# A change to a kernel

A Trainium2 kernel in raw Bass. Each change is traced through the code before it is run; then its result is given, and at the end why.

## The inputs

From the reference program:

~~~python
D_MODEL = 1024
BATCH = 1
SEQ = 128
DEPTH = 2
DEC_BATCH = 1
DEC_SEQ = 512
PAST_LEN = 256
GRID_W = 64
D_MIX = D_MODEL
N_DIFF_HEADS = 4
DIFF_HEAD_DIM = 64
DIFF_V_DIM = 2 * DIFF_HEAD_DIM
D_DIFF_QK = N_DIFF_HEADS * 2 * DIFF_HEAD_DIM
D_DIFF = N_DIFF_HEADS * DIFF_V_DIM
N_MLA_HEADS = 4
MLA_NOPE_DIM = 64
MLA_ROPE_DIM = 32
MLA_V_DIM = 128
Q_LORA = 256
KV_LORA = 128
D_MLA = N_MLA_HEADS * MLA_V_DIM
D_IN_PROJ = 2 * D_DIFF_QK + D_DIFF + Q_LORA + KV_LORA + MLA_ROPE_DIM
D_FF = 2816
N_EXPERTS = 8
TOP_K = 2
D_FF_EXPERT = 1408
N_DENSE = (DEPTH + 1) // 2
N_MOE = DEPTH // 2
ROPE_THETA = 10000.0
RMS_EPS = 1e-6
Q_BLOCK = 128
kernel_name = "hymba_diffmla_diffusion_step"
~~~

The reference program's inputs, by name, type and shape:

~~~text
x_prompt: float32 [1, 128, 1024]
x_sample: float32 [1, 512, 1024]
cache_diff_k: float32 [1, 2, 256, 4, 128]
cache_diff_v: float32 [1, 2, 256, 4, 128]
cache_mla_ckv: float32 [1, 2, 256, 128]
cache_mla_krope: float32 [1, 2, 256, 32]
c: float32 [1, 1024]
c_ctx: float32 [1024]
w_ada: float32 [2, 1024, 6144]
b_ada: float32 [2, 6144]
norm_mix_g: float32 [2, 1024]
norm_ffn_g: float32 [2, 1024]
w_in: float32 [2, 1024, 1952]
mla_q_norm_g: float32 [2, 256]
mla_kv_norm_g: float32 [2, 128]
w_uq: float32 [2, 256, 384]
w_uk: float32 [2, 128, 256]
w_uv: float32 [2, 128, 512]
diff_lq1: float32 [2, 64]
diff_lk1: float32 [2, 64]
diff_lq2: float32 [2, 64]
diff_lk2: float32 [2, 64]
diff_subln_g: float32 [2, 128]
w_o: float32 [2, 1024, 1024]
w_gate: float32 [1, 1024, 2816]
w_up: float32 [1, 1024, 2816]
w_down: float32 [1, 2816, 1024]
router: float32 [1, 1024, 8]
moe_w_gate: float32 [1, 8, 1024, 1408]
moe_w_up: float32 [1, 8, 1024, 1408]
moe_w_down: float32 [1, 8, 1408, 1024]
final_norm_g: float32 [1024]
~~~

## The kernel

This version passes the check below. Parts that the changes do not touch are left out, as marked.

~~~python
import math
from contextlib import ExitStack
import numpy as np
import concourse.bass as bass
from concourse import mybir
P = 128
D_MODEL, KC = 1024, 8
N_LAT, N_PROMPT = 512, 128
T = N_LAT + N_PROMPT
TX = T + 2
TT = T // P
PAST = 256
# ... lines 13 to 20 left out
NE, D_FFE, FCE = 8, 1408, 11
SLOTS = 17
# ... lines 23 to 32 left out
TH = T // 2
# ... lines 34 to 39 left out
DCH = 512
# ... lines 41 to 50 left out
EPIECE_AT = {p[:3]: n for n, p in enumerate(EPIECES)}
# ... lines 52 to 86 left out
def weight_pieces():
# ... lines 88 to 90 left out
    for l in range(DEPTH):
# ... lines 92 to 97 left out
        if l == 0:
            for half, js in enumerate(FF_HALF):
# ... lines 100 to 103 left out
PIECES = weight_pieces()
PIECE_AT = {p: n for n, p in enumerate(PIECES)}
EARLY = 7
WARM = 9
SQ_LAYER = [("mix", k) for k in range(8)] + [("lora", k) for k in range(3)] \
# ... lines 109 to 114 left out
def plan():
# ... lines 116 to 130 left out
    for l in range(DEPTH):
# ... lines 132 to 135 left out
        for g in range(3):
            m(("lora", l, g), "lora_scaled" if l else "lora_ready", g + 1)
# ... lines 138 to 168 left out
        if l == 0:
            x(("norm", l, "ffn"), "var_ready", 4 * l + 4)
            for half, js in enumerate(FF_HALF):
# ... lines 172 to 193 left out
MAIN, AUX, MAIN_FREED, AUX_FREED = plan()
NO_PRODUCT = {n for label, n in MAIN.items() if label[0] in ("left out", "prompt_scores", "ada0", "kr")}
NOT_COUNTED = {n for label, n in AUX.items() if label[0] in ("ada0", "logits") or label[-1] in ("ckv", "cq")}
def products(label):
    n = MAIN[label]
    return 1 + next(k for k in range(n) if n - 1 - k not in NO_PRODUCT)
# ... lines 200 to 202 left out
def sub_pieces():
    subs, labels = [], []
    n_first = 0
    def add(label, piece, ks, cs, group, sem="main_done"):
        labels.append(label)
        value = {"main_done": MAIN, "aux_done": AUX}[sem][group] + 1 if sem != "down_first" else group
        subs.append((piece, ks, cs, (sem, value)))
    for l in range(DEPTH):
        add(("lora", l, 0), ("in", l, 1792, 128), (0, KC), (0, P), ("lora", l, 0))
        for g in (1, 2):
            add(("lora", l, g), ("in", l, 1536, 256), (0, KC), ((g - 1) * P, g * P), ("lora", l, g))
# ... lines 214 to 217 left out
        for half in range(2):
# ... lines 219 to 223 left out
        if l == 0:
            for half, js in enumerate(FF_HALF):
# ... lines 226 to 233 left out
    return subs, {label: n for n, label in enumerate(labels)}
SUBS, SUB_AT = sub_pieces()
OWN_SLOT = {("lora", 0, 0): SUBS_KEPT, ("lora", 0, 1): SUBS_KEPT + 1, ("lora", 1, 0): SUBS_KEPT + 6}
# ... lines 237 to 240 left out
    for label in SUB_AT:
# ... lines 242 to 249 left out
def piece_freed(n):
    if PIECES[n][0] == "ada":
        return "w_used", 4 * sum(p[0] == "ada" for p in PIECES[:n + 1])
    return "t_split", max(q for q, sub in enumerate(SUBS) if sub[0] == PIECES[n]) + 1
# ... lines 254 to 256 left out
M_LAST = {tt: n for n, (tt, _) in enumerate(M_ITEMS)}
# ... lines 258 to 266 left out
def build(nc, d):
# ... lines 268 to 285 left out
    with ctx:
# ... lines 287 to 289 left out
        def sem(name):
            sems[name] = ctx.enter_context(nc.semaphore(name))
            return sems[name]
# ... lines 293 to 305 left out
        ident, ones, before = sb("ident", [P, P]), sb("ones", [P, P]), sb("before", [P, P])
        small = sb("small", [P, 64 + 5 + SLOTS + 32])
        tri8 = small[:, 0:64].rearrange("p (a b) -> p a b", a=8)
        steps = small[:, 64:69]
        slot_rows = small[:, 69:69 + SLOTS]
        group_sum = small[:, 69 + SLOTS:101 + SLOTS]
# ... lines 312 to 334 left out
        HT = KC * TX
# ... lines 336 to 379 left out
        h_lo = split_at("h_lo", [P, KC, TX], -HT)
        h_hi = split_at("h_hi", [P, KC, TX], h_split_at)
# ... lines 382 to 422 left out
        assert xg_at + HT <= HT + ATT + 1024 and small_at + 2 * D_MODEL <= tok_at
        assert tok_at + TT * D_MODEL <= HT + sub_at
        onehot = rb[:].rearrange("p (t n) -> p t n", t=TT)
        token_rstd, router32 = rv[:, 11], cond32[:, :, 0:NE]
        w_hi = zsplit("w_hi", [P, SPLITS, PIECE_F])
        w_lo = zsplit("w_lo", [P, SPLITS, PIECE_F])
        xs_at = at[0]
        xs_hi, xs_lo = zsplit("xs_hi", [P, KC, P]), zsplit("xs_lo", [P, KC, P])
        ea_hi, ea_lo = zsplit("ea_hi", [P, FCE, P]), zsplit("ea_lo", [P, FCE, P])
        xs = zcut(D_MODEL)
        eact = zcut(D_FFE)
        esil = zcut(2 * 512, "p (s n) -> p s n", s=2)
        ybuf = zcut(D_MODEL)
        fin_row = zcut(D_MODEL)
        assert at[0] <= HT + AR
        picked = mraw_f32[:, 0:2 * TT * D_MODEL].rearrange("p (t c n) -> p t c n", t=TT, c=2)
        gate_row = [in_cos[:, c * D_MODEL:(c + 1) * D_MODEL] for c in range(2)]
        iota_row, hot_part, hot = sq[:, 0, 0:P], sq[:, 0, P:2 * P], sq[:, 1].rearrange("p (t n) -> p t n", t=TT)
        hot_t = rb[:]
        def x_tok(t):
            return x_t[:, :, t * P:(t + 1) * P]
        def as_blocks(row):
            return row.rearrange("p (k n) -> p k n", k=KC)
        ps = ctx.enter_context(nc.psum_tensor("ps", [P, 8 * 512], f32))
        def pair(n):
            return ps[:, 1024 * n:1024 * n + T]
        def main_pair(label):
            return pair(MAIN[label] % 3)
        AUXP = pair(3)
        def halves(ap):
            return ap.rearrange("p (c n) -> p c n", c=2)[:, :, 0:TH]
# ... lines 454 to 460 stand in the diff
        ones_ready = sem("ones_ready")
        layer_w_in, cache_k_in, cache_v_in, cache_c_in = ([sem(f"{n}{l}") for l in range(DEPTH)] for n in
                                                          ("layer_w_in", "cache_k_in", "cache_v_in", "cache_c_in"))
        kr_copied, kr_summed, kr_done, uq_out = (sem(n) for n in ("kr_copied", "kr_summed", "kr_done", "uq_out"))
        main_done, aux_done = sem("main_done"), sem("aux_done")
        cond_ready, lam_exp, lam_prod_ready, mod_ready = sem("cond_ready"), sem("lam_exp"), sem("lam_prod_ready"), sem("mod_ready")
        mod_late, mod_rows, mods_in = sem("mod_late"), sem("mod_rows"), [sem(f"mods_in{i}") for i in range(2)]
        ada_rows, late_rows, groups_done = sem("ada_rows"), sem("late_rows"), sem("groups_done")
        gain_ready = sem("gain_ready")
        sums_turned = sem("sums_turned")
        sq_ready, sq_used, acc_ready = sem("sq_ready"), sem("sq_used"), sem("acc_ready")
        var_ready, std_ready, xn_ready, h_ready = sem("var_ready"), sem("std_ready"), sem("xn_ready"), sem("h_ready")
        head_sq, hvar_ready, hstd_ready, tok_normed = (sem(n) for n in ("head_sq", "hvar_ready", "hstd_ready", "tok_normed"))
        lora_ready, raw_ready, rot_used, rope_done = (sem(n) for n in ("lora_ready", "raw_ready", "rot_used", "rope_done"))
        lat_normed, prompt_q = sem("lat_normed"), sem("prompt_q")
        vd_ready, km_ready, vm_ready, vm_early, kr_spread = (sem(n) for n in ("vd_ready", "km_ready", "vm_ready", "vm_early", "kr_spread"))
        scores_done, max_ready, exp_done, p_ready = (sem(n) for n in ("scores_done", "max_ready", "exp_done", "p_ready"))
        tr_done, pt_ready, pv_done, pv_evac, inv_ready = (sem(n) for n in ("tr_done", "pt_ready", "pv_done", "pv_evac", "inv_ready"))
        o_turned, o_hi, o_split = sem("o_turned"), sem("o_hi"), sem("o_split")
        mid_bank = sem("mid_bank")
        x_upd = sem("x_upd")
        silu_ready, hid_product, hid_hi_ready, hid_ready = (sem(n) for n in ("silu_ready", "hid_product", "hid_hi_ready", "hid_ready"))
        lora_scaled = sem("lora_scaled")
        gate_scaled, up_scaled, shift_hi, shift_split = (sem(n) for n in ("gate_scaled", "up_scaled", "shift_hi", "shift_split"))
        t_hi, t_split, down_first = sem("t_hi"), sem("t_split"), sem("down_first")
        h_hi_ready, h_split = sem("h_hi_ready"), sem("h_split")
        norm_sums, norm_rstd = sem("norm_sums"), sem("norm_rstd")
        lg_ready, lmax_ready, lexp_ready, sel_ready, rank_ready, rows_ready = (sem(n) for n in ("lg_ready", "lmax_ready", "lexp_ready", "sel_ready", "rank_ready", "rows_ready"))
        htok_scaled, htok_ready = sem("htok_scaled"), sem("htok_ready")
        no_tokens, tokens_out, tokens_in, rows_out = (sem(n) for n in ("no_tokens", "tokens_out", "tokens_in", "rows_out"))
        shift_rows_moved = sem("shift_rows_moved")
# ... lines 492 to 520 left out
        rotary_in = (const_in, 16 * 6), (const_in, 16 * (6 + len(TABLES)))
# ... lines 522 to 530 left out
        def sub_raw(q):
            piece, (k0, k1), (c0, c1), _ = SUBS[q]
            n = PIECE_AT[piece]
            w = P if piece[0] == "down" else (piece[3] if piece[0] == "in" else 256)
            kk = len(FF_HALF[piece[1]]) if piece[0] == "down" else KC
# ... lines 536 to 545 left out
        def map_step(i):
            return 768 if i < D_LAT else 512
        def score_at(f, i):
            return (1024 if f else 1536) * (i % 2)
        assert score_at(0, D_LAT) == 1024 * (MAIN[("prompt_scores", 0)] % 3) == 1024 * (MAIN[("prompt_scores", 1)] % 3)
        def turned_at(f, i=0):
            return 3072 if f == 0 else 0 if i == N_ITEMS - 1 else 2048
        def values_at(f, lat, i=0):
            return turned_at(f, i) + 768 if lat else ADA_AT
        def item(f, i):
            qt, h = (D_ITEMS, M_ITEMS)[f][i]
            return qt, range(HEADS) if h is None else (h,), qt < TT - 1
        def stats(f, i, c):
            qt, heads, _ = item(f, i)
            return stat[:, HEADS * qt + heads[0]:HEADS * qt + heads[-1] + 1, c]
        O_AT, ADA_AT = 3072, 3584
        def small_weights_in(eng, l):
            eng.dma_start(wkr, w_in[l, :, :, 1920:1952]).then_inc(layer_w_in[l], 16)
            eng.dma_start(wuq, d["w_uq"][l].rearrange("(k p) n -> p k n", p=P)).then_inc(layer_w_in[l], 16)
            eng.dma_start(wuk, d["w_uk"][l]).then_inc(layer_w_in[l], 16)
            eng.dma_start(wuv, d["w_uv"][l]).then_inc(layer_w_in[l], 16)
        def caches_in(eng, l):
            eng.dma_start(ckv_t[:, 0:PAST], d["cache_ckv"][l]).then_inc(cache_c_in[l], 16)
            eng.dma_start(kr_t[NOPE:MQK, 0:PAST], d["cache_kr"][l]).then_inc(cache_c_in[l], 16)
            eng.dma_start(k_t[:, :, 0:PAST], d["cache_k"][l]).then_inc(cache_k_in[l], 16)
            eng.dma_start(v_n[:, 0:2, :], d["cache_v"][l]).then_inc(cache_v_in[l], 16)
        block = ctx.enter_context(nc.Block())
        @block.sync
        def _(sp):
            sp.dma_start(cond[:], d["cond"]).then_inc(cond_gates, 16)
            sp.dma_start(vecs[:], d["vecs"]).then_inc(vec_in, 16)
# ... lines 577 to 584 stand in the diff
                if n >= EARLY + RING:
                    wait_named(sp, piece_freed(n - RING))
                if kind[0] == "ada":
                    c, h = 512 * (kind[2] // 2), 4 * (kind[2] % 2)
                    sp.dma_start(slot.rearrange("p (k n) -> p k n", k=4), w_ada[kind[1]][:, h:h + 4, c:c + 512]).then_inc(arrival, 16)
                    return
                if kind[0] == "in":
                    src, c, w, kk = w_in[kind[1]], kind[2], kind[3], KC
                elif kind[0] == "o":
                    src, c, w, kk = w_o[kind[1]], kind[2] * 256, 256, KC
                elif kind[0] in ("gate", "up"):
                    src, c, w, kk = (w_gate if kind[0] == "gate" else w_up)[0], kind[1] * 256, 256, KC
                else:
                    js = FF_HALF[kind[1]]
                    src, c, w, kk = w_down[0, :, js[0]:js[-1] + 1, :], kind[2] * P, P, len(js)
                dst = slot[:, 0:kk * w].rearrange("p (k n) -> p k n", k=kk)
                sp.dma_start(dst, src[:, :, c:c + w]).then_inc(arrival, 16)
            def constants_in():
# ... lines 603 to 611 stand in the diff
                    sp.wait_ge(cond_ready, 2)
                    for c in range(2):
                        sp.dma_start(silu_rows[c], silu[:, c]).then_inc(vec_in, 16)
                if n == PIECE_AT["down", 1, 3]:
                    sp.wait_ge(mod_rows, 2 * len(MODS))
                    for dst, name in TABLES:
                        sp.dma_start(dst[:], d[name]).then_inc(const_in, 16)
                piece(n)
            def expert(s):
                return sp.value_load(slot_i[0:1, bass.ds(s, 1)], min_val=0, max_val=NE - 1)
            def expert_piece(e, n):
                u, c, k0, k1 = EPIECES[n]
                if u == "down":
                    src = m_down[:, bass.ds(e * FCE + k0, k1 - k0), DCH * c:DCH * (c + 1)]
                else:
                    src = (m_up if u == "up" else m_gate)[:, bass.ds(e * KC + k0, k1 - k0), CHUNKS[c][0]:CHUNKS[c][1]]
                dst = mraw[:, n % MRING, 0:piece_size(n)].rearrange("p (k n) -> p k n", k=k1 - k0)
                sp.dma_start(dst, src).then_inc(m_arrived[n % MRING], 16)
            sp.wait_ge(mod_rows, 2 * len(MODS))
            for c in range(2):
                sp.dma_start(gate_rows[c].rearrange("(k p) -> p k", p=P), mod[:, 1, 40:48, c], allow_slow_non_contiguous=True).then_inc(cond_gates, 16)
            for c in range(2):
                sp.dma_start(shift_rows[c].rearrange("(k p) -> p k", p=P), mod[:, 1, 24:32, c], allow_slow_non_contiguous=True).then_inc(shift_rows_moved, 16)
            sp.wait_ge(shift_rows_moved, 32)
            sp.wait_ge(pv_evac, items_before(DEPTH, 0))
            sp.wait_ge(kv_out, 16 * 4 * DEPTH)
            for c in range(2):
                sp.dma_start(shift_row[c], shift_rows[c].partition_broadcast(P)).then_inc(shift_rows_moved, 16)
            sp.wait_ge(rope_done, 9 * DEPTH)
            sp.wait_ge(cond_gates, 48)
            for c in range(2):
# ... lines 643 to 676 left out
        def _(pool):
# ... lines 678 to 686 left out
            pool.wait_ge(t_split, SUB_AT[("lora", 0, 0)] + 1)
# ... lines 688 to 704 left out
            for l in range(DEPTH):
                if l:
                    modulation_weights_in()
                    pool.wait_ge(main_done, MAIN[("lora", l, 0)] + 1)
                    small_weights_in(pool, l)
                    pool.wait_ge(main_done, MAIN[("lora", l, 2)] + 1)
# ... lines 711 to 790 left out
        def _(act):
            act.wait_ge(cond_gates, 16)
# ... lines 793 to 812 left out
            def modulate(n, l, which, split=True, ks=range(KC)):
                for k in ks:
                    act.wait_ge(xn_ready, 8 * n + k + 1)
                    s0 = 0 if which == 0 else 24
                    for c, (a, b) in enumerate(((0, N_LAT), (N_LAT, T))):
# ... lines 818 to 821 left out
                    if split:
                        act.wait_ge(h_ready, 8 * n + k + 1)
                        nc.scalar.activation(h_hi[:, k, 0:T], h_t[:, k, :], ACT.Copy).then_inc(h_hi_ready, 1)
# ... lines 825 to 844 left out
            for l in range(DEPTH):
                q = SUB_AT[("lora", l, 0)]
# ... lines 847 to 868 left out
                def low_rank_shifted(g):
                    act.wait_ge(lora_scaled, g + 1)
                    for c, (a, b) in enumerate(((0, N_LAT), (N_LAT, T))):
# ... lines 872 to 874 left out
                def low_rank_square(g):
                    act.wait_ge(lora_ready, 3 * l + g + 1)
                    square(l, "lora", g, lora_raw[:, g, :])
# ... lines 878 to 881 left out
                for g in range(0 if l else 3):
                    src = main_halves(("lora", l, g))
                    act.wait_ge(main_done, MAIN[("lora", l, g)] + 1)
                    if g < 2:
                        square(l, "lora", g, src, halves)
# ... lines 887 to 923 left out
                def attention(f, between, ahead=lambda i: None):
                    base = items_before(l, f)
                    def exps(i):
# ... lines 927 to 936 left out
                        for n, h in enumerate(heads):
# ... lines 938 to 944 left out
                    def values_out(i):
# ... lines 946 to 959 left out
                        for n, h in enumerate(heads):
# ... lines 961 to 1005 left out
                def modulation_rows_in():
                    if l == 0:
                        act.wait_ge(aux_done, AUX[("uv tail", l)] + 1)
                        act.wait_ge(vec_in, 64)
                        act.dma_start(cond_rows.rearrange("p c s n -> p (c s n)"),
                                      silu_rows.rearrange("c p k -> (c p k)").partition_broadcast(P)).then_inc(vec_in, 16)
                def turned_hi(f, tt, n):
                    act.wait_ge(o_turned, N_TURN * l + n + 1)
                    nc.scalar.activation(h_hi[:, 4 * f:4 * f + 4, tt * P:(tt + 1) * P],
# ... lines 1015 to 1024 left out
                for k in range(KC):
# ... lines 1026 to 1036 left out
                    if l:
                        if k == 0:
                            act.wait_ge(gain_ready, 5 + KC - GAINS_EARLY)
                        for c, (a, b) in enumerate(((0, N_LAT), (N_LAT, T))):
# ... lines 1041 to 1046 left out
                    if l == 0:
                        if k == 0 or k >= GAINS_EARLY:
                            act.wait_ge(gain_ready, 3 + max(0, k - GAINS_EARLY + 1))
                        for c, (a, b) in enumerate(((0, N_LAT), (N_LAT, T))):
                            ins = nc.scalar.activation(f_hi[:, k, a:b], x_t[:, k, a:b], ACT.Copy, scale=gain[:, 0, 1, k, c:c + 1])
                        ins.then_inc(h_hi_ready, 1)
# ... lines 1053 to 1058 left out
                if l == 0:
                    for half, js in enumerate(FF_HALF):
                        for j in js:
                            act.wait_ge(gate_scaled, j + 1)
                            for c, (a, b) in enumerate(((0, N_LAT), (N_LAT, T))):
# ... lines 1064 to 1075 left out
                        for d_ in range(KC):
# ... lines 1077 to 1079 left out
                            if half:
# ... lines 1081 to 1084 left out
                                for c, (a, b) in enumerate(((0, N_LAT), (N_LAT, T))):
                                    ins = nc.scalar.activation(f_hi[:, d_, a:b], x_t[:, d_, a:b], ACT.Copy, scale=gain[:, 1, 0, d_, c:c + 1])
                                ins.then_inc(h_hi_ready, 1)
# ... lines 1088 to 1090 left out
            nc.scalar.activation(logits_t[:, 0:TH], ps[:, 3072:3072 + TH], ACT.Copy)
            nc.scalar.activation(logits_t[:, TH:TX], ps[:, 3584:3584 + TX - TH], ACT.Copy).then_inc(logits_out, 1)
# ... lines 1093 to 1104 left out
            nc.scalar.activation(ps[:, 2048:3072].rearrange("p (k n) -> p k n", k=KC), ident[:].unsqueeze(1).to_broadcast([P, KC, P]),
# ... lines 1106 to 1200 left out
        def _(dve):
# ... lines 1202 to 1206 left out
            dve.wait_ge(vec_in, 32)
# ... lines 1208 to 1242 left out
            def norm(n, l, v, aux_label, split=None, beside=lambda k: None):
# ... lines 1244 to 1247 left out
                for k in range(KC + 2):
# ... lines 1249 to 1252 left out
                    beside(k)
            def first_norm():
# ... lines 1255 to 1272 left out
                q = SUB_AT[("lora", 0, 0)]
# ... lines 1274 to 1303 left out
            def low_part(k, split):
                dve.wait_ge(h_hi_ready, split + k + 1)
                nc.vector.tensor_tensor(h_lo[:, k, 0:T], h_t[:, k, :], h_hi[:, k, 0:T].bitcast(f32),
                                        ALU.subtract).then_inc(h_split, 1)
# ... lines 1308 to 1350 left out
            def residual(l, label, d_, g0):
                dve.wait_ge(main_done, MAIN[label] + 1)
                o = 1024 * (MAIN[label] % 3)
                for a, b, bank, c in ((0, TH, 0, 0), (TH, N_LAT, 1, 0), (N_LAT, T, 1, 1)):
                    src = ps[:, o + 512 * bank + a - TH * bank:o + 512 * bank + b - TH * bank]
# ... lines 1356 to 1358 left out
            for l in range(DEPTH):
# ... lines 1360 to 1363 left out
                q = SUB_AT[("lora", l, 0)]
                def low_rank_scaled(g):
                    m = MAIN[("lora", 1, g)]
                    dve.wait_ge(main_done, m + 1)
                    nc.vector.tensor_tensor(halves(lora_raw[:, g, :]), main_halves(("lora", 1, g)), halves(rb[:]), ALU.mult)
                    o = 1024 * (m % 3) + 512 + TH
# ... lines 1370 to 1387 left out
                dve.wait_ge(sq_used, sq_at(l, "lora", 0) + 1)
# ... lines 1389 to 1394 left out
                dve.wait_ge(sq_used, sq_at(l, "lora", 2) + 1)
# ... lines 1396 to 1428 left out
                def attention(f, between, start=lambda: None):
# ... lines 1430 to 1443 left out
                    def combine(i):
# ... lines 1445 to 1454 left out
                        for n, h in enumerate(heads):
# ... lines 1456 to 1493 left out
                def turned_lo(f, tt, n):
# ... lines 1495 to 1497 left out
                    lo, hi = h_lo[:, 4 * f:4 * f + 4, a], h_hi[:, 4 * f:4 * f + 4, a].bitcast(f32)
# ... lines 1499 to 1503 left out
                def row_mods(first, count):
                    for row in range(first, first + count):
# ... lines 1506 to 1509 left out
                        if row == 0:
                            dve.wait_ge(vec_in, 80)
# ... lines 1512 to 1524 left out
                def beside(i):
                    if i == 1:
                        dve.wait_ge(hstd_ready, l + 1)
                        link(nc.vector.reciprocal(ss, var))
                    if turn_at(i - 1):
                        turned_lo(*turn_at(i - 1), turns_before(i - 1))
                    if 1 <= i <= TT:
                        nc.vector.tensor_tensor(d_tok[:, i - 1], d_tok[:, i - 1],
                                                stat[:, HEADS * (i - 1):HEADS * i, 6].unsqueeze(2).to_broadcast([P, HEADS, P]),
                                                ALU.mult).then_inc(tok_normed, 1)
                    if i in (13, 14):
                        sub_rest(SUB_AT[("o", l, 0)] + i - 13)
                    if l == 0:
                        row_mods(rows_until_item(i), rows_in_item(i))
                    if l or i // 5 >= len(ADA_PAIRS) // 2:
                        return
                    if i % 5 == 1:
                        late_rows_turned(2 * (i // 5))
                    if i % 5 == 3:
                        late_rows_turned(2 * (i // 5) + 1)
                    if i % 5 == 4:
                        late_mods(i // 5)
                attention(1, beside, lambda: latent_values((aux_done, AUX[("uv tail", l)] + 1), KT - 2, KT, 3072))
# ... lines 1548 to 1554 left out
                def scaled_rest(k, n=0, which=1):
                    dve.wait_ge(h_hi_ready, 8 * (n + 1) + k + 1)
                    for c, (a, b) in enumerate(((0, N_LAT), (N_LAT, T))):
                        ins = nc.vector.scalar_tensor_tensor(f_lo[:, k, a:b], x_t[:, k, a:b], gain[:, n, which, k, c:c + 1],
                                                             f_hi[:, k, a:b].bitcast(f32), ALU.mult, ALU.subtract)
                    ins.then_inc(h_split, 1)
# ... lines 1561 to 1591 left out
                def shift_of(label, j, u):
                    o = 1024 * (MAIN[label] % 3) + 512 + TH
                    return nc.vector.tensor_copy(shift_part[:, j % 2, u, :], ps[:, o:o + 2])
                if l == 0:
                    for half, js in enumerate(FF_HALF):
                        for j in js:
# ... lines 1598 to 1612 left out
                            for c, (a, b) in enumerate(((0, N_LAT), (N_LAT, T))):
# ... lines 1614 to 1669 left out
            link(nc.vector.tensor_tensor(flat(cmp_b[:]), flat(cmp_b[:]), small[:, 0:64].unsqueeze(1).to_broadcast([P, TT, NE * NE]), ALU.mult))
# ... lines 1671 to 1850 left out
        def _(pe):
            LAT, PRM = slice(0, N_LAT), slice(N_LAT, T)
            def claim_main(label):
                m = MAIN[label]
                if m >= 3:
                    name, val = MAIN_FREED[m - 3]
                    pe.wait_ge(sems[name], val)
                return main_pair(label)
# ... lines 1859 to 1877 left out
                pe.wait_ge(acc_ready, n)
                both(AUXP, ones[:], rb[:], True, True).then_inc(aux_done, 1)
            def keep_busy(label, n, rows=cos_d):
                out = claim_main(label)
                for _ in range(n):
                    nc.tensor.matmul(out[:, 0:N_LAT], ones[:], rows[:, 0:N_LAT], start=True, stop=True)
            pe.drain().then_inc(pc_done, SPLITS)
            pe.wait_ge(lam_prod_ready, 1)
            pe.wait_ge(ones_ready, 1)
            lam_ps = claim_main(("lam",))
            nc.tensor.matmul(lam_ps[:, 0:4], ones[0:HD, :], lam_prod[:].rearrange("p l m -> p (l m)"),
                             start=True, stop=True).then_inc(main_done, 1)
            pe.wait_ge(cond_ready, 1)
            def ada(l, c, out):
                w = arrived(("ada", l, c)).rearrange("p (k n) -> p k n", k=4)
                half = c % 2
                for g in range(4):
                    nc.tensor.matmul(out[32 * g:32 * g + 32, :], cond32[:, 4 * half + g, :], w[:, g, :],
                                     start=half == 0, stop=half == 1, tile_position=(0, 32 * g)).then_inc(w_used, 1)
            def sum_groups(rows, out):
                pairs = rows.rearrange("p u (c q i) -> p q u c i", q=4, i=32)
                for g in range(4):
                    nc.tensor.matmul(out[32 * g:32 * g + 32, :].rearrange("p (u c i) -> p u c i", u=2, i=2), group_sum,
                                     pairs[:, g, :, :, 0:2], start=True, stop=True, tile_position=(0, 32 * g)).then_inc(sums_turned, 1)
            def first_ada(i, halves=(0, 1)):
                if i >= 2:
                    o = 3072 + 512 * (i - 2)
                else:
                    o = 1024 * (MAIN[("ada0", i)] % 3)
                for c in halves:
                    ada(0, 2 * ADA_FIRST[i] + c, ps[:, o:o + 512])
# ... lines 1909 to 1914 stand in the diff
                    sum_groups(ada_row0[:, 2:4], ps[:, 3072:3088])
            norm_row = claim_main(("norm0",))
            for _ in range(WARM):
                nc.tensor.matmul(norm_row[:, 0:N_LAT], ones[:], ones[:, 0:1].to_broadcast([P, N_LAT]), start=True, stop=True)
            claim_main(("ada0", 0))
            first_ada(0, (0,))
            pe.wait_ge(acc_ready, 1)
            o = 1024 * (MAIN[("norm0",)] % 3) + 1024 - TT
            for t in range(TT):
# ... lines 1924 to 1930 stand in the diff
                                       start=True, stop=True)
            ins.then_inc(main_done, products(("norm0",)))
            claim_main(("ada0", 1))
            first_ada(1)
            first_turn(0)
            keep_busy(("lora", 0, 0), 3, x_t[:, 0, :])
            claim_aux(("ada0", 2))
            for l in range(DEPTH):
                def split_sub(label):
# ... lines 1940 to 1946 stand in the diff
                    for k in range(KC):
                        pe.wait_ge(ready[0], ready[1] + k + 1)
                        for label in labels:
                            if k == 0:
                                ws[label] = split_sub(label)
                            w = ws[label]
# ... lines 1953 to 1960 stand in the diff
                    o = 1024 * (MAIN[label] % 3)
                    for k in range(k0, k1):
                        for n, (a, b) in enumerate(((w_lo_, x_hi), (w_hi_, x_lo), (w_hi_, x_hi))):
                            for half in range(2):
                                wide = TH + half * extra
                                ins = nc.tensor.matmul(ps[:, o + 512 * half:o + 512 * half + wide], a[:, k - k0, :],
                                                       b[:, k, TH * half:TH * half + wide],
                                                       start=k == 0 and n == 0, stop=k == kn - 1 and n == 2)
                    return ins
                def split_down(label, w, k0, k1, kn, ready):
                    w_hi_, w_lo_ = w
                    o = 1024 * (MAIN[label] % 3)
                    for k in range(k0, k1):
                        if ready is not None:
                            pe.wait_ge(hid_ready, ready + k + 1)
                        for n, (a, b) in enumerate(((w_lo_, hid_hi[:, k, :]), (w_hi_, hid_lo(k)), (w_hi_, hid_hi[:, k, :]))):
                            for half in range(2):
                                ins = nc.tensor.matmul(ps[:, o + 512 * half:o + 512 * half + TH], a[:, k - k0, :],
                                                       b[:, TH * half:TH * half + TH],
                                                       start=k == 0 and n == 0, stop=k == kn - 1 and n == 2)
                    return ins
                def project(label):
                    claim_main(label)
                    split_both(label, split_sub(label), h_hi, h_lo, 0, KC, KC).then_inc(main_done, products(label))
                def key_part():
                    claim_main(("kr", l))
                    pe.wait_ge(layer_w_in[l], 16 * N_LAYER_W)
                    o = 1024 * (MAIN[("kr", l)] % 3)
                    for k0 in (0, 4):
                        for n, part in enumerate((h_lo, h_hi)):
                            for half in range(2):
                                for g in range(4):
                                    ins = nc.tensor.matmul(ps[32 * g:32 * g + 32, o + 512 * half:o + 512 * half + TH], wkr[:, k0 + g, :],
                                                           part[:, k0 + g, TH * half:TH * half + TH].bitcast(f32), start=k0 == 0 and n == 0,
                                                           stop=k0 == 4 and n == 1, tile_position=(0, 32 * g))
                                    if k0 == 4 and n == 1 and half == 1:
                                        ins.then_inc(groups_done, 1)
                def key_sums():
                    rows = slice(NOPE, MQK)
                    claim_main(("kr_sum", l))
                    pe.wait_ge(kr_copied, l + 1)
                    both(main_pair(("kr_sum", l))[rows], group_sum, kr_raw, True, True, (0, NOPE)).then_inc(main_done, 1)
# ... lines 2003 to 2013 stand in the diff
                    project_group([("lora", l, 0)], (h_split, 16), f_hi, f_lo, 2,
                                  lambda k: sum_chunks(3, ("norm", 1, "mix")) if k == 4 else None)
                    for g in (1, 2):
                        project_group([("lora", l, g)], (h_split, 16), f_hi, f_lo, 2)
                    project_group([("rope", l, 0)], (h_split, 24))
                key_part()
                claim_aux(("norm", l, "ckv"))
                sum_square(l, "lora", 0, True, True).then_inc(sq_used, 1)
                project(("rope", l, 1))
                claim_aux(("norm", l, "cq"))
                for g in (1, 2):
                    sum_square(l, "lora", g, g == 1, g == 2).then_inc(sq_used, 1)
                key_sums()
                for r in range(2, 8):
                    project(("rope", l, r))
                def value_tile(v):
                    half, t = v // TT, v % TT
                    if v < 8:
                        claim_main(("vd", l, v))
                        out = main_pair(("vd", l, v))[:, 0:256]
                    else:
                        out = ps[:, 3072 + 512 * (v - 8):3328 + 512 * (v - 8)]
                    for kh in range(2):
                        whi, wlo = split_sub(("vd", l, half, kh))
                        for k in range(4 * kh, 4 * kh + 4):
                            tile = slice(t * P, (t + 1) * P)
                            nc.tensor.matmul(out, h_lo[:, k, tile], whi[:, k % 4, :], start=k == 0, stop=False)
                            nc.tensor.matmul(out, h_hi[:, k, tile], wlo[:, k % 4, :], start=False, stop=False)
                            ins = nc.tensor.matmul(out, h_hi[:, k, tile], whi[:, k % 4, :], start=False, stop=k == KC - 1)
                    return ins
                for v in range(8):
                    value_tile(v).then_inc(main_done, products(("vd", l, v)))
                def attention(f, last_values, values_ready, beside, first=lambda i: None):
                    base = items_before(l, f)
                    def scores(i):
# ... lines 2049 to 2054 left out
                        if f and not lat:
                            for n, h in enumerate(heads):
# ... lines 2057 to 2062 left out
                        if not lat:
                            for n, h in enumerate(heads):
                                for m, (r0, r1) in enumerate(((0, HD), (HD, P))):
# ... lines 2066 to 2071 left out
                        for m, (r0, r1) in enumerate(rows):
                            q = q_t[r0:r1, h, qt * P:(qt + 1) * P]
                            parts = ((512, 768), (0, 512)) if m == 0 else ((256, 768), (0, 256))
                            for n, (a, z) in enumerate(parts):
# ... lines 2076 to 2082 left out
                    def transposes(i):
# ... lines 2084 to 2096 left out
                        for k in range(6 if item(f, i)[2] else len(item(f, i)[1])):
                            ins = nc.tensor.transpose(ps[:, o + k * P:o + (k + 1) * P], e_buf[:, i % 2, 0, k * P:(k + 1) * P], ident[:])
                        ins.then_inc(tr_done, 1)
                    def values(i):
# ... lines 2101 to 2111 left out
                        else:
                            if f and l == 0:
                                pe.wait_ge(mod_late, len(ADA_PAIRS) // 2)
                            for n, h in enumerate(heads):
# ... lines 2116 to 2121 left out
                    for i in range(N_ITEMS):
# ... lines 2123 to 2135 left out
                        beside(i)
# ... lines 2137 to 2147 left out
                def latent_query(label, c):
                    out = claim_main(label)
                    for k in range(2):
                        ins = both(out, wuq[:, k, c * P:(c + 1) * P], cq_t[:, k, :], k == 0, k == 1)
                    ins.then_inc(main_done, products(label))
                def latent_keys(g):
                    claim_main(("uk", l, g))
# ... lines 2155 to 2159 left out
                def latent_values(n):
                    o = 1024 * (MAIN[("uv", l, n)] % 3)
                    claim_main(("uv", l, n))
                    for k, v in enumerate(range(*UV_TILES[n])):
                        ins = nc.tensor.matmul(ps[:, o + 512 * k:o + 512 * k + 512], ckv_t[:, v * P:(v + 1) * P], wuv, start=True, stop=True)
                    ins.then_inc(main_done, products(("uv", l, n)))
# ... lines 2166 to 2195 left out
                def turn_out(f, tt, n):
# ... lines 2197 to 2202 left out
                    for h in range(HEADS):
                        src = d_tok[:, tt, h, :] if f == 0 else m_out(tt)[:, h, :]
                        ins = nc.tensor.transpose(ps[:, O_AT + h * P:O_AT + (h + 1) * P], src, ident[:])
# ... lines 2206 to 2217 left out
                def beside(i):
                    if l == 0 and i % 5 in (0, 2) and i // 5 < len(ADA_PAIRS) // 2:
                        late_ada(2 * (i // 5) + (i % 5 == 2))
                    if turn_at(i):
                        turn_out(*turn_at(i), turns_before(i))
                    if i == N_ITEMS - 3:
                        pe.wait_ge(exp_done, items_before(l, 1) + N_ITEMS - 1)
                        claim_main(("o", l, 0))
                        pe.wait_ge(o_split, N_TURN * l + TT)
                        first_out(0, 1)
                def first_out(k0, k1):
                    return split_both(("o", l, 0), [p[:, k0:k1, :] for p in split_sub(("o", l, 0))], h_hi, h_lo, k0, k1, KC)
                attention(1, last_value_rows, lambda: pe.wait_ge(vm_early, 2 * l + 2), beside, first)
# ... lines 2231 to 2234 left out
                first_out(4, KC).then_inc(main_done, products(("o", l, 0)))
                for d_ in range(1, KC):
                    claim_main(("o", l, d_))
                    split_both(("o", l, d_), split_sub(("o", l, d_)), h_hi, h_lo, 0, KC, KC).then_inc(main_done, 1)
                if l == 0:
                    pe.wait_ge(shift_split, 1)
                    for half, js in enumerate(FF_HALF):
                        for j in js:
                            if j == 0:
                                project_group([("gate", 0), ("up", 0)], (h_split, 8), f_hi, f_lo, 2,
# ... lines 2245 to 2247 left out
                            for u in ("gate", "up"):
                                claim_main((u, j))
                                split_both((u, j), split_sub((u, j)), f_hi, f_lo, 0, KC, KC, 2).then_inc(main_done, 1)
                        kn = len(js)
                        for d_ in range(KC):
                            claim_main(("down", half, d_))
                            for part in range(2):
                                w = split_sub(("down", half, d_, part))
# ... lines 2256 to 2260 left out
            for k in range(KC):
                pe.wait_ge(xg_ready, k + 1)
                g = k % 4
                for half in range(2):
                    wide = TH + 2 * half
                    ins = nc.tensor.matmul(ps[32 * g:32 * g + 32, 3072 + 512 * half:3072 + 512 * half + wide], cond32[:, k, :],
                                           xg[:, k, TH * half:TH * half + wide], start=k < 4, stop=k >= 4, tile_position=(0, 32 * g))
                    if k >= 4 and half == 1:
                        ins.then_inc(groups_done, 1)
            claim_main(("token_sq",))
# ... lines 2271 to 2275 left out
            claim_main(("token_logits",))
# ... lines 2277 to 2284 left out
            def htok_rows(t):
                claim_main(("htok", t))
                o = 1024 * (MAIN[("htok", t)] % 3)
                for k in range(KC):
                    ins = nc.tensor.transpose(ps[:, o + k * P:o + (k + 1) * P], xg[:, k, t * P:(t + 1) * P], ident[:])
# ... lines 2290 to 2300 left out
            def x_transposes(half):
                bank = turn_bank(("xa", "xb")[half])
                for k in range(4):
                    ins = nc.tensor.transpose(ps[:, 512 * bank + k * P:512 * bank + (k + 1) * P],
                                              xs[:, (4 * half + k) * P:(4 * half + k + 1) * P], ident[:])
                return ins
            def x_turn(t):
                if t < TT - 1:
                    claim_main(("xtok", t))
                    o, done, by = 1024 * (MAIN[("xtok", t)] % 3), main_done, products(("xtok", t))
# ... lines 2311 to 2314 left out
                for k in range(KC):
                    ins = nc.tensor.transpose(ps[:, o + k * P:o + (k + 1) * P], x_t[:, k, t * P:(t + 1) * P], ident[:])
# ... lines 2317 to 2337 left out
            def expert_products(s, last):
                def tr(c):
# ... lines 2340 to 2347 left out
                    for n, k in enumerate(range(*BLK[c])):
                        ins = nc.tensor.transpose(ps[:, 512 * bank + n * P:512 * bank + (n + 1) * P],
                                                  eact[:, k * P:(k + 1) * P], ident[:])
                    ins.then_inc(etr_done, 1)
                def use(*ns):
                    for n in ns:
# ... lines 2354 to 2360 left out
                        if u == "down":
                            pe.wait_ge(etr_evac, 2 + 5 * s + TR_OF[2 if k0 == 7 else 1] + 1)
                            o, kn, x_hi, x_lo = 3072 + DCH * c, FCE, ea_hi, ea_lo
                        else:
                            o, kn, x_hi, x_lo = 512 * bank_of(c, u == "up"), KC, xs_hi, xs_lo
# ... lines 2366 to 2368 left out
                        for k in range(k0, k1):
                            ins = split_product(ps[:, o:o + w], x_hi[:, k, :], x_lo[:, k, :], hi[:, k - k0, :], lo[:, k - k0, :],
# ... lines 2371 to 2378 left out
                if last:
                    pe.wait_ge(hot_ready, 1)
                    for t in range(TT):
                        ins = nc.tensor.transpose(ps[:, 1024 + t * P:1024 + (t + 1) * P], hot[:, t, :], ident[:])
# ... lines 2383 to 2394 left out
            for t in range(TT):
                pe.wait_ge(both_weighed, t + 1)
                claim_main(("moe", t))
                o = 1024 * (MAIN[("moe", t)] % 3)
                for half in range(2):
                    nc.tensor.matmul(ps[:, o + 512 * half:o + 512 * half + 512], ident[:], picked[:, t, 0, 512 * half:512 * half + 512],
# ... lines 2401 to 2406 left out
def constants():
    t = np.arange(N_LAT)
    rows, cols = (t // GRID_W).astype(np.float32), (t % GRID_W).astype(np.float32)
    def axial(width):
        half = width // 4
        freqs = np.float32(THETA) ** (-np.arange(half, dtype=np.float32) / np.float32(half))
        cos, sin = [], []
        for block, pos in enumerate((rows, cols)):
# ... lines 2415 to 2424 left out
    out["ident"] = np.eye(P, dtype=np.float32)
    out["before"] = np.triu(np.ones((P, P), np.float32), 1)
    small = np.concatenate([np.tril(np.ones((NE, NE)), -1).ravel(), np.r_[-1, np.arange(1, TT) * P], np.arange(SLOTS) * P])
# ... lines 2428 to 2430 left out
    out["small"] = np.concatenate([np.broadcast_to(small, (P, small.size)), group], axis=1).astype(np.float32)
# ... lines 2432 to 2483 left out
~~~

## The check

Each version is built for the chip and then run in the instruction-level simulator with its race detector on. The run must end, and the outputs must be finite and agree with the reference within bounds. A version can fail by a data race, a semaphore race, a deadlock, NaN or inf, wrong values, a read of memory that it has not written, or a refusal by the build. The simulator fills memory that was never written with NaN and refuses most reads of bytes that still belong to an earlier tile.

## Change 1, to the kernel above

~~~diff
--- before.py
+++ after.py
@@ -454,7 +454,7 @@
         def main_halves(label):
             n = MAIN[label] % 3
             return halves(ps[:, 1024 * n:1024 * n + 1024])
-        const_in, small_in, vec_in, cond_gates = sem("const_in"), sem("small_in"), sem("vec_in"), sem("cond_gates")
+        const_in, small_in, ident_in, vec_in, cond_gates = sem("const_in"), sem("small_in"), sem("ident_in"), sem("vec_in"), sem("cond_gates")
         x_in = [sem(f"x_in{c}") for c in range(4)]
         w_in_ring = [sem(f"w_arrived{i}") for i in range(RING)]
         w_used, cond_zero = sem("w_used"), sem("cond_zero")
@@ -577,8 +577,6 @@
             sp.dma_start(lam_in[:], d["lam"]).then_inc(vec_in, 16)
             for c in range(4):
                 sp.dma_start(x_t[:, 2 * c:2 * c + 2, :], d["x_t"][:, 2 * c:2 * c + 2, :]).then_inc(x_in[c], 16)
-            sp.dma_start(small[:], d["small"]).then_inc(small_in, 16)
-            sp.dma_start(ident[:], d["ident"]).then_inc(small_in, 16)
             def piece(n):
                 kind = PIECES[n]
                 slot, arrival = piece_place(n), piece_arrival(n)[0]
@@ -603,9 +601,13 @@
                 for dst, name in (*TABLES, (before, "before")):
                     sp.dma_start(dst[:], d[name]).then_inc(const_in, 16)
                 sp.dma_start(router_w[:], d["router"].rearrange("m (k p) n -> (m p) k n", p=P)).then_inc(const_in, 16)
-            for n in range(3):
+            for n in range(2):
                 piece(n)
-            for n in range(3, len(PIECES)):
+            sp.dma_start(ident[:], d["ident"]).then_inc(ident_in, 16)
+            for n in range(2, 4):
+                piece(n)
+            sp.dma_start(small[:], d["small"]).then_inc(small_in, 16)
+            for n in range(4, len(PIECES)):
                 if n == 11:
                     wait_named(sp, piece_freed(PIECE_AT["in", 0, 1536, 256]))
                     constants_in()
@@ -1909,6 +1911,7 @@
             def first_turn(v):
                 pe.wait_ge(ada_rows, 2 * v + 2)
                 if v == 0:
+                    pe.wait_ge(small_in, 16)
                     o = 1024 * (MAIN[("ada0", 1)] % 3) + 512
                     sum_groups(ada_row0[:, 0:2], ps[:, o:o + 16])
                 else:
@@ -1924,7 +1927,7 @@
                 ins = nc.tensor.matmul(ps[:, o + t:o + t + 1], rb[:, t * P:(t + 1) * P], ones[:, 0:1], start=True, stop=True)
             ins.then_inc(norm_sums, 1)
             first_ada(0, (1,))
-            pe.wait_ge(small_in, 32)
+            pe.wait_ge(ident_in, 16)
             pe.wait_ge(norm_rstd, 1)
             for t in range(TT):
                 ins = nc.tensor.matmul(norm_row[:, t * P:(t + 1) * P], token_rstd[:, t:t + 1].to_broadcast([P, P]), ident[:],
@@ -1940,7 +1943,7 @@
                     q = SUB_AT[label]
                     pe.wait_ge(t_split, q + 1)
                     return sub_of(HI, q), sub_of(LO, q)
-                def project_group(labels, ready, x_hi=h_hi, x_lo=h_lo, extra=0, beside=lambda k: None, inside=lambda k: None):
+                def project_group(labels, ready, x_hi=h_hi, x_lo=h_lo, extra=0, beside=lambda k: None):
                     ws = {}
                     for label in labels:
                         claim_main(label)
@@ -1953,8 +1956,29 @@
                             ins = split_both(label, [p[:, k:k + 1, :] for p in w], x_hi, x_lo, k, k + 1, KC, extra)
                             if k == KC - 1:
                                 ins.then_inc(main_done, products(label))
-                            if label == labels[0]:
-                                inside(k)
+                        beside(k)
+                def first_group(beside, inside):
+                    labels = [("lora", 0, g) for g in range(3)]
+                    for label in labels:
+                        claim_main(label)
+                    for k in range(KC):
+                        pe.wait_ge(h_hi_ready, k + 1)
+                        for label in labels:
+                            w_hi_, w_lo_ = split_sub(label)
+                            o = 1024 * (MAIN[label] % 3)
+                            for n, w in enumerate((w_lo_, w_hi_)):
+                                for half in range(2):
+                                    nc.tensor.matmul(ps[:, o + 512 * half:o + 512 * half + TH], w[:, k, :],
+                                                     h_hi[:, k, TH * half:TH * half + TH], start=k == 0 and n == 0, stop=False)
+                            inside(k, label)
+                        pe.wait_ge(h_split, k + 1)
+                        for label in labels:
+                            o = 1024 * (MAIN[label] % 3)
+                            for half in range(2):
+                                ins = nc.tensor.matmul(ps[:, o + 512 * half:o + 512 * half + TH], split_sub(label)[0][:, k, :],
+                                                       h_lo[:, k, TH * half:TH * half + TH], start=False, stop=k == KC - 1)
+                            if k == KC - 1:
+                                ins.then_inc(main_done, products(label))
                         beside(k)
                 def split_both(label, w, x_hi, x_lo, k0, k1, kn, extra=0):
                     w_hi_, w_lo_ = w
@@ -2003,11 +2027,11 @@
                 def last_sums(k):
                     if k in (1, 2):
                         first_ada(k + 1)
-                def last_turn(k):
-                    if k == 3:
+                def last_turn(k, label):
+                    if (k, label) == (3, ("lora", 0, 0)):
                         first_turn(1)
                 if l == 0:
-                    project_group([("lora", l, g) for g in range(3)], (h_split, 0), beside=last_sums, inside=last_turn)
+                    first_group(last_sums, last_turn)
                     project(("rope", l, 0))
                 else:
                     pe.wait_ge(shift_split, 2)
~~~

### Trace

1. The hunks in order.
   - Semaphores: a new `ident_in` is created beside `small_in`.
   - Sync queue head: the loads of `small` and `ident`, both on `small_in`, are removed from before the pieces.
   - Sync piece loop: pieces 0 and 1, then `ident` on `ident_in`, then pieces 2 and 3, then `small` on `small_in`, then the loop from 4.
   - `first_turn`: for `v == 0` a new wait `small_in` 16.
   - Norm row: `small_in` 32 becomes `ident_in` 16.
   - `project_group` loses `inside`. A new `first_group` does three labels in main pairs (banks 0 to 5) with waits on `h_hi_ready` and `h_split`.
   - `last_turn` takes a label, and the layer 0 call uses `first_group`.

2. Sync order. Can the later loads be held behind a wait that needs them? `piece(n)` waits only `if n >= EARLY + RING`, with `EARLY = 7`, so pieces 0 to 3 do not wait. The loop's `if n == 11:` guards `wait_named`, `constants_in()` and `sp.wait_ge(cond_ready, 2)`; its first trip used to be 3 and is now 4. The later guard is `PIECE_AT["down", 1, 3]`, far beyond. Each of pieces 0, 1, 2, 3 and 4 onward is issued once, none lost and none doubled. Both constants are issued before any wait of that loop. Closed by `for n in range(4, len(PIECES))`.

3. Counts. `ident_in` gets one increment of 16 and is waited at 16. `small_in` now gets one load, so its final value is 16, and `first_turn(0)` waits 16. Each semaphore has exactly one DMA, so a partial mix of two loads cannot meet either wait. This matters because the Trainium skill's DMA page says two DMAs sharing a semaphore can meet an intermediate count early and that completion is not FIFO. The old wait 32 was the full total and the new ones are full totals as well.

4. Who on TensorE reads `ident` and `small` first? The printed order is lam, `sum_groups` not yet, `norm0` warm-up with `ones`, `first_ada(0, (0,))`, the `rb` sums, `first_ada(0, (1,))`, then `pe.wait_ge(ident_in, 16)` and the product that reads `ident[:]`. `ada` reads `cond32` and weight pieces only. `group_sum` is a slice of `small`; its first reader is `sum_groups(ada_row0[:, 0:2], ...)`, directly after `pe.wait_ge(small_in, 16)`. `first_turn(1)` and `key_sums` read it later on the same queue, after that wait. Closed on TensorE.

5. Other readers of the two tensors. ACT reads `ident[:]` in the `ps[:, 2048:3072]` activation after the layers, and DVE reads `small[:, 0:64]` in the routing. Both sit after waits on main and aux products that TensorE issues after its own two waits, so the loads are ordered before them. Whether a left-out line waits on `small_in` at 32 is not shown; such a line would never be met now. Nothing printed does so.

6. Could `first_turn(0)` waiting for `small` block something `small` needs? The load needs no engine progress (step 2). No cycle.

7. `first_group`, claims. `keep_busy(("lora", 0, 0), ...)` has already claimed the first pair; the loop claims lora 0, 1, 2 before any product, as `project_group` did. With `% 3`, three consecutive main numbers take three different pairs, so six banks. The claim waits are the same and come at the same place.

8. First trip, k = 0. `pe.wait_ge(h_hi_ready, 1)`. Who increments it? `modulate` does `activation(h_hi[:, k, 0:T], ...).then_inc(h_hi_ready, 1)` after `h_ready` 8n+k+1. DVE's `low_part` waits `h_hi_ready, split + k + 1` before it reads `h_hi[:, k]`, so with split 0 the value k+1 names chunk k. Later norms use 8(n+1)+k+1 in `scaled_rest`, which agrees with eight for the first norm. Does `h_hi_ready` 1 cover both halves? The activation writes 0:T in one instruction, and the increment is on it. The matmuls read columns 0:320 and 320:640, inside T.

9. Products at k = 0. For each label: w_lo × h_hi in both halves with `start=True` (n = 0), then w_hi × h_hi with start False. The two halves lie at o and o+512, separate banks, so each start clears only its own bank. After `h_split` 1, w_hi × h_lo follows with start False. The three terms are those of `split_both`: w_lo·x_hi, w_hi·x_lo, w_hi·x_hi. Only the summing order changes. Interleaved labels share no bank, so no start clears another group's bits.

10. Middle trip, k = 3. `h_hi_ready` 4, lora 0's four hi products, then `inside(3, ("lora",0,0))` calls `first_turn(1)`: wait `ada_rows` 4, then `sum_groups` into `ps[:, 3072:3088]`, bank 6. Bank 6 is outside the six accumulating banks. `first_ada(2)` at k = 1 writes bank 6 (3072) and `first_ada(3)` at k = 2 writes bank 7 (3584); both still precede it through `beside(k)`. The `ada_rows` wait is unchanged.

11. Does `first_turn(1)` before `h_split` 4 create a cycle? Formerly it followed `h_split` 4 and lora 0's products of k = 3. Those products carry no increment, so every TensorE increment issued before the turn is the same as before. A producer of `ada_rows` on DVE or ACT therefore waits for nothing now postponed. TensorE's added waits are on `h_hi_ready`, which `low_part` needs anyway before `h_split`. No cycle.

12. Last trip, k = 7. `h_hi_ready` 8, `h_split` 8, then for each label both halves with `stop=True`, and `ins`, the second half, carries `main_done` by `products(label)`, in order 0, 1, 2. Matmuls complete in program order, so the last product completes every earlier one of that label. Totals and order equal the old ones. Is `ins` set at that point? Yes, in the half loop above it.

13. Weights. `split_sub(label)` is called each k and waits `t_split` q+1 again, a repeated satisfied wait. The subs are added as `(0, KC), (0, P)`, so `w[:, k, :]` is [128, 128] for k to 7, which the old slice `p[:, k:k+1, :]` also required. `[0]` is the HI part. The slots are freed on `main_done` of their group, incremented only at k = 7 after all reads. Are all three subs live together? They were before too, all claimed at k = 0 and read to k = 7.

14. Operand types. `h_hi`, `h_lo` and the subs pair in one matmul as in `split_both`, with no `bitcast`. Output is 320 fp32 columns, inside a bank. Legal.

15. Is any call left with `inside`? The layer 1 calls pass at most `beside` in sixth position. The gate call's tail is left out; its visible part gives five arguments and a sixth may follow, and whether it uses `inside` is not shown. `beside(k)` stays in the k loop of `project_group`, at the same indentation.

16. One more semaphore: the printed list is below the 256 on the core, of which some are reserved.

17. Weighing. No fault follows from the printed lines. The riskiest new access is TensorE's read of `h_hi[:, k]` ahead of `h_split`; it is closed by `.then_inc(h_hi_ready, 1)` on the ACT copy that writes 0:T. What remains is an unseen wait on `small_in` at 32 or an unseen `inside=`. The forecast is a pass.

Verdict before the run: it passes the check (chance of passing: 88 in 100).

### Result

The version passed the check. It also gave the right result on a Trainium2 chip.

## Why change 1 passed

A near version failed with a semaphore race:

~~~text
SemaphoreRace: PE (I-5465) waits for semaphore $101 small_in >= 16, which can be met by SP (I-93) (incremented it to 16) and also by SP (I-96) (incremented it to 32): on hardware the wait may pass after either.
~~~

From that version to this one:

~~~diff
--- before.py
+++ after.py
@@ -455,5 +455,5 @@
             n = MAIN[label] % 3
             return halves(ps[:, 1024 * n:1024 * n + 1024])
-        const_in, small_in, vec_in, cond_gates = sem("const_in"), sem("small_in"), sem("vec_in"), sem("cond_gates")
+        const_in, small_in, ident_in, vec_in, cond_gates = sem("const_in"), sem("small_in"), sem("ident_in"), sem("vec_in"), sem("cond_gates")
         x_in = [sem(f"x_in{c}") for c in range(4)]
         w_in_ring = [sem(f"w_arrived{i}") for i in range(RING)]
@@ -604,5 +604,5 @@
             for n in range(2):
                 piece(n)
-            sp.dma_start(ident[:], d["ident"]).then_inc(small_in, 16)
+            sp.dma_start(ident[:], d["ident"]).then_inc(ident_in, 16)
             for n in range(2, 4):
                 piece(n)
@@ -1912,5 +1912,5 @@
                 pe.wait_ge(ada_rows, 2 * v + 2)
                 if v == 0:
-                    pe.wait_ge(small_in, 32)
+                    pe.wait_ge(small_in, 16)
                     o = 1024 * (MAIN[("ada0", 1)] % 3) + 512
                     sum_groups(ada_row0[:, 0:2], ps[:, o:o + 16])
@@ -1928,5 +1928,5 @@
             ins.then_inc(norm_sums, 1)
             first_ada(0, (1,))
-            pe.wait_ge(small_in, 16)
+            pe.wait_ge(ident_in, 16)
             pe.wait_ge(norm_rstd, 1)
             for t in range(TT):
~~~

The change splits the loads of `ident` and `small`, because TensorE needs them at different times. The place where this could most easily break is the wait for the first of them. In the near version both DMAs raised `small_in`, `ident` to 16 and `small` to 32, and TensorE waited `small_in` 16 before it read `ident[:]`.

The message names that wait: it can be met by SP (I-93), which brought the count to 16, and also by SP (I-96), which brought it to 32. These are likely the `ident` and `small` loads. The message gives the fault: two different increments can meet this one wait. The Trainium skill's DMA page gives the chip's reason: DMAs from one engine do not complete in FIFO order, and increments of two DMAs in flight on one semaphore can fill a count early.

The line that keeps it right is `sp.dma_start(ident[:], d["ident"]).then_inc(ident_in, 16)`. Each semaphore then has one load in the printed lines, and `pe.wait_ge(ident_in, 16)` and `pe.wait_ge(small_in, 16)` each ask for its full total. The old wait of 32 was safe for the same reason: it was the total of both loads.

In `first_group`, `.then_inc(h_hi_ready, 1)` on the copy into `h_hi[:, k, 0:T]` covers the early reads.

The trace in hindsight. The forecast was right. Step 3 decided it: one DMA on each semaphore, each wait at the full total, and partial counts of two loads named as the danger. The near version failed on exactly that.

One step misstates a line: step 13 gives all three subs the columns `(0, P)`, but the code adds lora 1 and lora 2 with `((g - 1) * P, g * P)`, so lora 2 takes columns P to 2P of its piece. Each sub is still 128 columns wide, so the step's conclusion stands.

Step 5 left open an unseen wait on `small_in` at 32, and step 15 an unseen `inside=`; the pass settles both, since the run ended. Step 5's ordering of the ACT and DVE reads, and steps 10 and 11 on the `ada_rows` producers, rested partly on left-out lines; the pass and the right result on the chip support them.

To carry over. When a change moves apart two DMA loads that shared one semaphore and waits for the first alone, check that each load has its own semaphore, or that the second load's increment is ordered after the wait or after the first load's increment, since otherwise a wait below the total of both can be met by either.
